# Softmax normalisation of the attention probabilities divided between GpSimd and VectorE, with one completion semaphore per engine

A Trainium2 kernel in raw Bass, reviewed for correctness before it was run.

## The reference

~~~python
import math
import jax
import jax.numpy as jnp
from jax import lax
import numpy as np
D_MODEL = 1024
BATCH = 1
SEQ = 256
DEPTH = 1
DEC_BATCH = 1
DEC_SEQ = 1024
PAST_LEN = 128
HEAD_DIM = 64
A_HEADS = 8
A_KV_HEADS = 2
A_GROUP = A_HEADS // A_KV_HEADS
B_HEADS = 8
B_KV_HEADS = 2
B_GROUP = B_HEADS // B_KV_HEADS
A_WIDTH = A_HEADS * HEAD_DIM
B_WIDTH = B_HEADS * HEAD_DIM
KV_A_WIDTH = A_KV_HEADS * HEAD_DIM
KV_B_WIDTH = B_KV_HEADS * HEAD_DIM
Q_BLOCK = 128
WINDOW = 128
GRID_W = 64
ROPE_THETA = 10000.0
AXIS_DIM = HEAD_DIM // 2
N_BUCKETS = 32
MAX_DISTANCE = 128
N_EXPERTS = 16
CAPACITY_FACTOR = 2
D_FF = 2048
N_MOD = 6
EPS = 1e-6
NEG_INF = -1e30
SPLIT_POINTS = (
    A_WIDTH,
    A_WIDTH + KV_A_WIDTH,
    A_WIDTH + 2 * KV_A_WIDTH,
    A_WIDTH + 2 * KV_A_WIDTH + B_WIDTH,
    A_WIDTH + 2 * KV_A_WIDTH + B_WIDTH + KV_B_WIDTH,
    A_WIDTH + 2 * KV_A_WIDTH + B_WIDTH + 2 * KV_B_WIDTH,
    A_WIDTH + 2 * KV_A_WIDTH + B_WIDTH + 2 * KV_B_WIDTH + D_MODEL,
)
IN_COLS = A_WIDTH + 2 * KV_A_WIDTH + B_WIDTH + 2 * KV_B_WIDTH + 2 * D_MODEL
kernel_name = "hybrid_bidir_encoder_ec_moe"
def rms_norm(x, g):
    xf = x.astype(jnp.float32)
    y = xf * lax.rsqrt(jnp.mean(xf * xf, axis=-1, keepdims=True) + EPS)
    return (y * g.astype(jnp.float32)).astype(x.dtype)
def axial_angles(n_tokens):
    rows = n_tokens // GRID_W
    row_pos = jnp.repeat(jnp.arange(rows, dtype=jnp.float32), GRID_W)
    col_pos = jnp.tile(jnp.arange(GRID_W, dtype=jnp.float32), rows)
    inv_freq = ROPE_THETA ** (-jnp.arange(0, AXIS_DIM, 2, dtype=jnp.float32) / AXIS_DIM)
    return row_pos[:, None] * inv_freq, col_pos[:, None] * inv_freq
def rotate_axis(x, ang):
    xf = x.astype(jnp.float32)
    x1, x2 = jnp.split(xf, 2, axis=-1)
    cos = jnp.cos(ang)[None, :, None, :]
    sin = jnp.sin(ang)[None, :, None, :]
    return jnp.concatenate([x1 * cos - x2 * sin, x2 * cos + x1 * sin], axis=-1).astype(x.dtype)
def axial_rope(x, ang_r, ang_c):
    return jnp.concatenate([rotate_axis(x[..., :AXIS_DIM], ang_r),
                            rotate_axis(x[..., AXIS_DIM:], ang_c)], axis=-1)
def t5_bucket(rel):
    half = N_BUCKETS // 2
    max_exact = half // 2
    base = (rel > 0).astype(jnp.int32) * half
    n = jnp.abs(rel)
    large = max_exact + (jnp.log(jnp.maximum(n, 1).astype(jnp.float32) / max_exact)
                         / math.log(MAX_DISTANCE / max_exact) * (half - max_exact)).astype(jnp.int32)
    large = jnp.minimum(large, half - 1)
    return base + jnp.where(n < max_exact, n, large)
def global_attention(q, k, v):
    b, s = q.shape[0], q.shape[1]
    nb = s // Q_BLOCK
    qb = q.reshape(b, nb, Q_BLOCK, A_KV_HEADS, A_GROUP, HEAD_DIM).transpose(1, 0, 2, 3, 4, 5)
    def one_block(qi):
        logits = jnp.einsum('bqkgd,bskd->bkgqs', qi, k, preferred_element_type=jnp.float32)
        p = jax.nn.softmax(logits, axis=-1)
        return jnp.einsum('bkgqs,bskd->bqkgd', p.astype(v.dtype), v)
    o = lax.map(one_block, qb)
    return o.transpose(1, 0, 2, 3, 4, 5).reshape(b, s, A_WIDTH)
def window_attention(q, k, v, rel_bias, sink):
    b, s = q.shape[0], q.shape[1]
    nb = s // Q_BLOCK
    nside = WINDOW // Q_BLOCK
    span = Q_BLOCK + 2 * WINDOW
    pad = ((0, 0), (WINDOW, WINDOW), (0, 0), (0, 0))
    kblk = jnp.pad(k, pad).reshape(b, nb + 2 * nside, Q_BLOCK, B_KV_HEADS, HEAD_DIM)
    vblk = jnp.pad(v, pad).reshape(b, nb + 2 * nside, Q_BLOCK, B_KV_HEADS, HEAD_DIM)
    kw = jnp.concatenate([kblk[:, j:j + nb] for j in range(2 * nside + 1)], axis=2)
    vw = jnp.concatenate([vblk[:, j:j + nb] for j in range(2 * nside + 1)], axis=2)
    qb = q.reshape(b, nb, Q_BLOCK, B_KV_HEADS, B_GROUP, HEAD_DIM)
    logits = jnp.einsum('bnqkgd,bnskd->bnkgqs', qb, kw, preferred_element_type=jnp.float32)
    qpos = jnp.arange(Q_BLOCK)
    spos = jnp.arange(span)
    rel = spos[None, :] - WINDOW - qpos[:, None]
    band = jnp.abs(rel) <= WINDOW
    kabs = jnp.arange(nb)[:, None] * Q_BLOCK - WINDOW + spos[None, :]
    inside = (kabs >= 0) & (kabs < s)
    mask = band[None, :, :] & inside[:, None, :]
    bias = rel_bias.astype(jnp.float32)[t5_bucket(rel)]
    bias = bias.transpose(2, 0, 1).reshape(B_KV_HEADS, B_GROUP, Q_BLOCK, span)
    logits = jnp.where(mask[None, :, None, None], logits + bias, NEG_INF)
    sink_l = sink.astype(jnp.float32).reshape(B_KV_HEADS, B_GROUP)[:, :, None, None]
    m = jnp.maximum(jnp.max(logits, axis=-1, keepdims=True), sink_l)
    p = jnp.exp(logits - m)
    p = p / (jnp.sum(p, axis=-1, keepdims=True) + jnp.exp(sink_l - m))
    o = jnp.einsum('bnkgqs,bnskd->bnqkgd', p.astype(v.dtype), vw)
    return o.reshape(b, s, B_WIDTH)
def expert_choice_moe(h, w_router, w_e_gate, w_e_up, w_e_down):
    b, s, d = h.shape
    n = b * s
    cap = CAPACITY_FACTOR * n // N_EXPERTS
    t = h.reshape(n, d)
    aff = jax.nn.softmax(jnp.einsum('nd,de->ne', t, w_router, preferred_element_type=jnp.float32), axis=-1)
    g, idx = lax.top_k(aff.T, cap)
    xe = t[idx]
    hid = jax.nn.silu(jnp.einsum('ecd,edf->ecf', xe, w_e_gate)) * jnp.einsum('ecd,edf->ecf', xe, w_e_up)
    ye = jnp.einsum('ecf,efd->ecd', hid, w_e_down) * g[..., None].astype(h.dtype)
    out = jnp.zeros((n, d), ye.dtype).at[idx.reshape(-1)].add(ye.reshape(-1, d))
    return out.reshape(b, s, d)
def encoder_layer(x, c, ang_r, ang_c, w_ada, b_ada, norm1_g, w_in, q_norm_g, k_norm_g, sink,
                  w_branch_a, w_branch_b, w_out, norm2_g, w_router, w_e_gate, w_e_up, w_e_down, rel_bias):
    b, s = x.shape[0], x.shape[1]
    mod = (jax.nn.silu(c) @ w_ada + b_ada)[:, None, :]
    sh1, sc1, gt1, sh2, sc2, gt2 = jnp.split(mod, N_MOD, axis=-1)
    h = rms_norm(x, norm1_g) * (1 + sc1) + sh1
    qa, ka, va, qb, kb, vb, ga, gb = jnp.split(h @ w_in, SPLIT_POINTS, axis=-1)
    qa = axial_rope(rms_norm(qa.reshape(b, s, A_HEADS, HEAD_DIM), q_norm_g), ang_r, ang_c) * (HEAD_DIM ** -0.5)
    ka = axial_rope(rms_norm(ka.reshape(b, s, A_KV_HEADS, HEAD_DIM), k_norm_g), ang_r, ang_c)
    oa = global_attention(qa, ka, va.reshape(b, s, A_KV_HEADS, HEAD_DIM)) @ w_branch_a
    ob = window_attention(qb.reshape(b, s, B_HEADS, HEAD_DIM) * (HEAD_DIM ** -0.5),
                          kb.reshape(b, s, B_KV_HEADS, HEAD_DIM),
                          vb.reshape(b, s, B_KV_HEADS, HEAD_DIM), rel_bias, sink) @ w_branch_b
    merged = jax.nn.sigmoid(ga) * oa + jax.nn.sigmoid(gb) * ob
    x = x + gt1 * (merged @ w_out)
    h2 = rms_norm(x, norm2_g) * (1 + sc2) + sh2
    x = x + gt2 * expert_choice_moe(h2, w_router, w_e_gate, w_e_up, w_e_down)
    return x
def setup_inputs(seed: int = 0) -> dict:
    key = jax.random.key(seed)
    ks = jax.random.split(key, 24)
    def nrm(k, shape, scale):
        return jax.random.normal(k, shape, jnp.float32) * scale
    def gain(k, shape):
        return 1.0 + 0.02 * jax.random.normal(k, shape, jnp.float32)
    return {
        "x_prompt": nrm(ks[0], (BATCH, SEQ, D_MODEL), 1.0),
        "x_sample": nrm(ks[1], (DEC_BATCH, DEC_SEQ, D_MODEL), 1.0),
        "c_prompt": nrm(ks[2], (BATCH, D_MODEL), 1.0),
        "c_sample": nrm(ks[3], (DEC_BATCH, D_MODEL), 1.0),
        "w_ada": nrm(ks[4], (DEPTH, D_MODEL, N_MOD * D_MODEL), 0.5 * D_MODEL ** -0.5),
        "b_ada": nrm(ks[5], (DEPTH, N_MOD * D_MODEL), 0.01),
        "norm1_g": gain(ks[6], (DEPTH, D_MODEL)),
        "w_in": nrm(ks[7], (DEPTH, D_MODEL, IN_COLS), D_MODEL ** -0.5),
        "q_norm_g": gain(ks[8], (DEPTH, HEAD_DIM)),
        "k_norm_g": gain(ks[9], (DEPTH, HEAD_DIM)),
        "sink": nrm(ks[10], (DEPTH, B_HEADS), 0.5),
        "w_branch_a": nrm(ks[11], (DEPTH, A_WIDTH, D_MODEL), A_WIDTH ** -0.5),
        "w_branch_b": nrm(ks[12], (DEPTH, B_WIDTH, D_MODEL), B_WIDTH ** -0.5),
        "w_out": nrm(ks[13], (DEPTH, D_MODEL, D_MODEL), D_MODEL ** -0.5),
        "norm2_g": gain(ks[14], (DEPTH, D_MODEL)),
        "w_router": nrm(ks[15], (DEPTH, D_MODEL, N_EXPERTS), D_MODEL ** -0.5),
        "w_e_gate": nrm(ks[16], (DEPTH, N_EXPERTS, D_MODEL, D_FF), D_MODEL ** -0.5),
        "w_e_up": nrm(ks[17], (DEPTH, N_EXPERTS, D_MODEL, D_FF), D_MODEL ** -0.5),
        "w_e_down": nrm(ks[18], (DEPTH, N_EXPERTS, D_FF, D_MODEL), D_FF ** -0.5),
        "rel_bias": nrm(ks[19], (N_BUCKETS, B_HEADS), 0.5),
        "norm_f_g": gain(ks[20], (D_MODEL,)),
    }
def reference(x_prompt, x_sample, c_prompt, c_sample, w_ada, b_ada, norm1_g, w_in, q_norm_g, k_norm_g,
              sink, w_branch_a, w_branch_b, w_out, norm2_g, w_router, w_e_gate, w_e_up, w_e_down,
              rel_bias, norm_f_g):
    def trunk(x, c):
        ang_r, ang_c = axial_angles(x.shape[1])
        for l in range(DEPTH):
            x = encoder_layer(x, c, ang_r, ang_c, w_ada[l], b_ada[l], norm1_g[l], w_in[l], q_norm_g[l],
                              k_norm_g[l], sink[l], w_branch_a[l], w_branch_b[l], w_out[l], norm2_g[l],
                              w_router[l], w_e_gate[l], w_e_up[l], w_e_down[l], rel_bias)
        return rms_norm(x, norm_f_g)
    y_prompt = trunk(x_prompt, c_prompt)
    y_sample = trunk(x_sample, c_sample)
    return (y_prompt, y_sample)
_drawn_inputs = setup_inputs
def setup_inputs(seed=0):
    import zlib
    import numpy as np
    out = dict(_drawn_inputs(seed))
    spreads = {}
    factors = {'b_ada': 8.0,
     'norm1_g': 8.0,
     'q_norm_g': 8.0,
     'k_norm_g': 8.0,
     'sink': 8.0,
     'norm2_g': 8.0,
     'rel_bias': 5.213,
     'norm_f_g': 2.952}
    for name, (base, spread) in spreads.items():
        noise = np.random.default_rng([zlib.crc32(name.encode()), seed]).standard_normal(out[name].shape)
        drawn = base * np.exp(spread * noise) if base else spread * noise
        out[name] = jnp.asarray(drawn.astype(out[name].dtype))
    for name, factor in factors.items():
        out[name] = (out[name] * factor).astype(out[name].dtype)
    return out
~~~

## The kernel before

This version passed the check below.

Parts that the change does not touch are left out, as marked.

~~~python
from contextlib import ExitStack
import numpy as np
import concourse.bass as bass
from concourse import mybir
F32 = mybir.dt.float32
BF16 = mybir.dt.bfloat16
U32 = mybir.dt.uint32
ALU = mybir.AluOpType
ACT = mybir.ActivationFunctionType
AX = mybir.AxisListType
P = 128
D = 1024
KD = D // P
SEQ, DEC = 256, 1024
TOK = SEQ + DEC
NT = TOK // P
PT_TILES = SEQ // P
HD = 64
NPAIR = 4
QKV = 1536
WIN = 128
N_BUCKETS, MAX_DISTANCE = 32, 128
GRID_W, THETA = 64, 10000.0
NE = 16
CAP_S, CAP_P = 2 * DEC // NE, 2 * SEQ // NE
SLOTS = CAP_S + CAP_P
FF = 2048
KF = FF // P
EPS = 1e-6
NEG = -1e30
RELW = 511
CH = 4096
# ... lines 33 to 132 left out
def encoder(nc, x_p, x_s, c_p, c_s, w_ada, b_ada, n1g, w_in, qg, kg, sink, w_ba, w_bb, w_out, n2g, w_router,
            w_gate, w_up, w_down, rel_bias, nfg, rope_c, rope_s, onehot, y_p, y_s):
    items = attention_items()
    NI = len(items)
# ... lines 137 to 145 left out
    acc_d = [nc.dram_tensor("acc_prompt", [SEQ, D], F32).ap(), nc.dram_tensor("acc_sample", [DEC, D], F32).ap()]
    xn_d = [nc.dram_tensor("xn_prompt", [SEQ, D], F32).ap(), nc.dram_tensor("xn_sample", [DEC, D], F32).ap()]
    brow_d = nc.dram_tensor("bias_rows", [P * 8 * RELW + 8], F32)
# ... lines 149 to 152 left out
    with ExitStack() as ctx:
        def sb(name, shape, dt=F32):
            return ctx.enter_context(nc.sbuf_tensor(name, shape, dt))
        def sem(name):
            return ctx.enter_context(nc.semaphore(name))
# ... lines 158 to 176 left out
        V = at(25600, 2, NT, P)
# ... lines 178 to 195 left out
        PT = at(R3 + 2 * CH, 2, 2, 8, P)
# ... lines 197 to 202 left out
        MW = 3 * KD * P
# ... lines 204 to 215 left out
        B = 8 * CH
# ... lines 217 to 242 left out
        relc = sb("relc", [32, 8])
        st = sb("st", [P, 4, 2, 8])
        rs = sb("rs", [P, 2, 8])
        qs = sb("qs", [P, 5, 10])
# ... lines 247 to 253 left out
        idx = [sb("idx_p", [CAP_P, NE], U32), sb("idx_s", [CAP_S, NE], U32)]
        gv = [sb("gv_p", [CAP_P, NE]), sb("gv_s", [CAP_S, NE])]
        gidx = [sb("gidx_p", [CAP_P, 1], U32), sb("gidx_s", [CAP_S, 1], U32)]
        sidx = [sb("sidx_p", [CAP_P, 1], U32), sb("sidx_s", [CAP_S, 1], U32)]
        ps = ctx.enter_context(nc.psum_tensor("ps", [P, 8, 512], F32))
        small_in, table_in = sem("small_in"), sem("table_in")
        ada_in = [sem(f"ada_in{n}") for n in range(6)]
        win_in = sem("win_in")
        x_in = [sem(f"x_in{n}") for n in range(2)]
        bias_out, bias_in = sem("bias_out"), sem("bias_in")
        const = sem("const")
        relb_ready = sem("relb_ready")
        kz_zero = sem("kz_zero")
        t_done = sem("t_done")
        t_free = [sem(f"t_free{n}") for n in range(3)]
        cs_ready = sem("cs_ready")
        modrow_ready, mod_ready = sem("modrow_ready"), sem("mod_ready")
        brow_ready = sem("brow_ready")
        chain = sem("chain")
        ssq = sem("ssq")
        rms_in, rms_sqrt = sem("rms_in"), sem("rms_sqrt")
        xn_ready = sem("xn_ready")
        g_done, g_free = sem("g_done"), [sem(f"g_free{n}") for n in range(5)]
        q_in, q_sqrt, qf_ready = sem("q_in"), sem("q_sqrt"), sem("qf_ready")
        s_done, nm_ready, e_done, es_done = sem("s_done"), sem("nm_ready"), sem("e_done"), sem("es_done")
        b_done = sem("b_done")
        rinv_ready = sem("rinv_ready")
        pn_ready = sem("pn_ready")
        pv_done, o_done = sem("pv_done"), sem("o_done")
        dg_ready, gt_ready = sem("dg_ready"), sem("gt_ready")
        o_hi, hs_hi, hs_done, ws_hi, ws_done = sem("o_hi"), sem("hs_hi"), sem("hs_done"), sem("ws_hi"), sem("ws_done")
        mw_in, wo_in = [sem("mw_in0"), sem("mw_in1")], [sem("wo_in0"), sem("wo_in1")]
        m_done, sig_ready, mm_ready, merged_ready = sem("m_done"), sem("sig_ready"), sem("mm_ready"), sem("merged_ready")
        out_done, out_free = sem("out_done"), sem("out_free")
        xo_in = [sem("xo_in0"), sem("xo_in1")]
        x1_ready, xn2_ready = sem("x1_ready"), sem("xn2_ready")
        x1_out, xn2_out = [sem("x1_out0"), sem("x1_out1")], [sem("xn2_out0"), sem("xn2_out1")]
        r_done, rmax, rexp, aff_ready = sem("r_done"), sem("rmax"), sem("rexp"), sem("aff_ready")
        topk_ready, idx_ready = sem("topk_ready"), sem("idx_ready")
        w_ld = [sem(f"w_ld{n}") for n in range(3)]
        hi_done, lo_done = sem("hi_done"), sem("lo_done")
        prod_done, hid_done = sem("prod_done"), sem("hid_done")
        xe_mod = sem("xe_mod")
        nf_in = sem("nf_in")
        cidx, high = sem("cidx"), sem("high")
        gat = [sem("gat_p"), sem("gat_s")]
        sca = [sem("sca_p"), sem("sca_s")]
        xe_done, xe_ready = sem("xe_done"), sem("xe_ready")
        gu_done, sil_done = sem("gu_done"), sem("sil_done")
        dn_done, yT_done = sem("dn_done"), sem("yT_done")
        yt_done, ye_done, gated = sem("yt_done"), sem("ye_done"), sem("gated")
        f_in = [sem(f"f_in{n}") for n in range(NT)]
        f_ss, f_v, f_sq, y_ready, y_out = sem("f_ss"), sem("f_v"), sem("f_sq"), sem("y_ready"), sem("y_out")
        def bank_of(n):
            return 5 + n % 3
        def stage_half(h):
            return at(stage[h // 2 % 3] + CH // 2 * (h % 2), CH // 2)
        def split_half(h):
            parts = half_words(split[h // 2 % 6], 2, CH)
            return [parts[:, n, CH // 2 * (h % 2):CH // 2 * (h % 2 + 1)] for n in range(2)]
        AHEAD = 8
        xe_groups = [(0, 3), (3, 6), (6, 8)]
        n_exp = lambda i, hh: 2 * i + hh + 1
        def probs(i, hh):
            w = len(items[i][3]) * P
            return (Pb[:, i % 2, hh] if items[i][0] == 0 else PbB[:, i % 4, hh])[:, 0:w]
        n_add = lambda i, hh: 2 * sum(1 for x in items[:i] if x[0] == 1) + hh + 1
        block = ctx.enter_context(nc.Block())
        @block.sync
        def _(sp):
            rows = [(0, 8, c_p[0].rearrange("(r p) -> r p", p=P)), (8, 8, c_s[0].rearrange("(r p) -> r p", p=P)),
                    (16, 48, b_ada[0].rearrange("(r p) -> r p", p=P)),
                    (64, 8, n1g[0].rearrange("(r p) -> r p", p=P)), (72, 8, n2g[0].rearrange("(r p) -> r p", p=P))]
            for r, n, src in rows:
                sp.dma_start(vec[r:r + n, :], src).then_inc(small_in, 16)
            sp.dma_start(relc[:], rel_bias).then_inc(small_in, 16)
            sp.dma_start(oneh, onehot).then_inc(small_in, 16)
            for t in range(2):
                sp.dma_start(xt[:, t], token_rows(x_d, t)).then_inc(x_in[t], 16)
            for c in range(4):
                sp.dma_start(at(ada_slot[c], KD, 512), ada_v[:, :, c * 512:(c + 1) * 512]).then_inc(ada_in[c], 16)
            sp.dma_start(gains[:, 0], qg[0].partition_broadcast(P)).then_inc(table_in, 16)
            sp.dma_start(gains[:, 1], kg[0].partition_broadcast(P)).then_inc(table_in, 16)
            sp.dma_start(snk[:], sink[0].partition_broadcast(P)).then_inc(table_in, 16)
            sp.dma_start(tabs[:, 0], rope_c).then_inc(table_in, 16)
            sp.dma_start(tabs[:, 1], rope_s).then_inc(table_in, 16)
            sp.dma_start(tabs[:, 2], rope_c).then_inc(table_in, 16)
            sp.dma_start(tabs[:, 3], rope_s).then_inc(table_in, 16)
            for k in range(3):
                a, b = [(0, 3), (3, 6), (6, 8)][k]
                sp.dma_start(wr[:, a:b, :], w_router[0].rearrange("(k p) e -> p k e", p=P)[:, a:b, :])\
# ... lines 345 to 385 left out
            def load_chunk(e, c):
                dst = at(stage[c % 3], KD, 512) if c < 8 else at(stage[c % 3], KF, 256)
                sp.dma_start(dst, chunk_src(e, c)).then_inc(w_ld[c % 3], 16)
            for t in range(2):
# ... lines 390 to 397 left out
            def load_after(e, c):
# ... lines 399 to 403 left out
                if c < 9:
                    load_chunk(e, c + 3)
                else:
                    load_chunk(e + 1, c - 9)
            with sp.Fori(0, NE - 1) as e:
# ... lines 409 to 418 left out
            for t in range(NT):
                sp.wait_ge(y_ready, t + 1)
                sp.dma_start(token_rows(y_d, t), finy[:, t]).then_inc(y_out, 16)
            sp.wait_ge(y_out, 16 * NT)
        @block.gpsimd
        def _(gp):
            gp.memset(ident[:], 0.0).then_inc(const, 1)
            gp.memset(sel[:], 0.0).then_inc(const, 1)
            gp.memset(ones[:], 1.0).then_inc(const, 1)
            gp.memset(cS[:], 0.0).then_inc(const, 1)
            gp.wait_ge(const, 4)
            gp.affine_select(out=ident[:], in_=ident[:], compare_op=ALU.not_equal, fill=1.0, base=0,
                             pattern=[[-1, P]], channel_multiplier=1).then_inc(const, 1)
            for q in range(4):
                gp.affine_select(out=sel[:], in_=sel[:], compare_op=ALU.not_equal, fill=1.0, base=-32 * q,
                                 pattern=[[-1, 2]], channel_multiplier=1).then_inc(const, 1)
                gp.wait_ge(const, 6 + q)
            for s in steps:
                k = s[0]
                if k == "G" and s[1] == 0:
                    gp.wait_ge(bias_out, 16)
                    gp.wait_ge(t_done, job_at[(("AC", 3), 0)] + 1)
                    gp.memset(kz, 0.0).then_inc(kz_zero, 1)
                if k == "R":
                    i = s[1]
                    w = len(items[i][3]) * P
                    for hh in range(2):
                        gp.wait_ge(rinv_ready, 2 * i + hh + 1)
                        p_ = probs(i, hh)
                        gp.tensor_scalar(p_, p_, st[:, i % 4, hh, 3:4], None, ALU.mult).then_inc(pn_ready, 1)
                if k == "M":
                    n = (s[1] * 3 + s[2])
                    w = 256 if s[2] == 2 else 512
                    gp.wait_ge(mm_ready, n + 1)
                    gp.tensor_tensor(merged[:, s[1], s[2] * 512:s[2] * 512 + w], sig[:, n % 2, 0, 0:w],
                                     sig[:, n % 2, 1, 0:w], ALU.add).then_inc(merged_ready, 1)
                if k in ("XO",):
                    t = s[1]
                    gp.wait_ge(xn2_ready, t + 1)
                    gp.dma_start(token_rows(xn_d, t), xn2[:, t % 2]).then_inc(xn2_out[t % 2], 16)
                    gp.dma_start(token_rows(acc_d, t), x1[:, t % 2]).then_inc(x1_out[t % 2], 16)
            def gather():
                for b, dst in ((1, xeS), (0, xeP)):
                    gp.indirect_dma_start(out=dst, out_offset=None, in_=xn_d[b],
                                          in_offset=bass.IndirectOffsetOnAxis(ap=gidx[b][:, 0:1], axis=0))\
                        .then_inc(gat[b], 16)
            def gate(n=None):
                if n is not None:
                    gp.wait_ge(gated, n)
                gp.tensor_tensor(spare[:, 0:1], ones[:, 0:1], ones[:, 1:2], ALU.add).then_inc(gated, 1)
            def split_rows(mods, highs):
                for n, (d0, d1) in enumerate(xe_groups):
                    gp.wait_ge(xe_mod, mods + n + 1)
                    gp.tensor_tensor(xeT[:, 0, d0:d1], xe32[:, d0:d1],
                                     ones[:, 0:d1 - d0].unsqueeze(2).to_broadcast([P, d1 - d0, SLOTS]), ALU.mult).then_inc(high, 1)
                    gp.wait_ge(high, highs + n + 1)
                    gp.tensor_tensor(xeT[:, 1, d0:d1], xe32[:, d0:d1], xeT[:, 0, d0:d1], ALU.subtract)\
                        .then_inc(xe_ready, 1)
            def split_hidden(e, f):
                gp.wait_ge(prod_done, 16 * e + f + 1)
                gp.tensor_tensor(hidT[:, 0, f], hid32[:, f % 4], ones[:, 0:1].to_broadcast([P, SLOTS]), ALU.mult).then_inc(high, 1)
                gp.wait_ge(high, 19 * e + f + 4)
                gp.tensor_tensor(hidT[:, 1, f], hid32[:, f % 4], hidT[:, 0, f], ALU.subtract).then_inc(hid_done, 1)
# ... lines 482 to 495 left out
            def expert_pool(e, last):
# ... lines 497 to 520 left out
                for b, src in ((1, yeS), (0, yeP)):
                    gp.indirect_dma_start(out=acc_d[b], out_offset=bass.IndirectOffsetOnAxis(ap=sidx[b][:, 0:1], axis=0),
                                          in_=src, in_offset=None, compute_op=ALU.add).then_inc(sca[b], 16)
                gp.wait_ge(sca[0], 16 * e + 16)
                gp.wait_ge(sca[1], 16 * e + 16)
# ... lines 526 to 530 left out
        def _(ac):
# ... lines 532 to 539 left out
            for s in steps:
# ... lines 541 to 550 left out
                if k == "AR":
                    c = s[1]
                    b, free = job(s)
                    if c >= 2:
                        ac.wait_ge(t_done, job_at[(("AC", c - 2), 0)] + 1)
                    ac.activation((modrow0 if c < 4 else modrow1)[:, c % 2], b, ACT.Copy).then_inc(modrow_ready, 1)
                if k == "XP":
                    t = s[1]
# ... lines 559 to 564 left out
                if k == "G":
# ... lines 566 to 569 left out
                    for c in range(3):
# ... lines 571 to 573 left out
                        if c:
                            v0 = 128 if c == 1 else 384
                            if t == 0:
                                ac.wait_ge(kz_zero, 1)
# ... lines 578 to 592 left out
                if k == "Q":
                    t = s[1]
                    for br in range(2):
                        b, free = job(s, br)
                        ac.activation(qT[:, br, :, t * P:(t + 1) * P], b.rearrange("p (j q) -> p j q", j=NPAIR),
                                      ACT.Copy, scale=1.0 if br == 0 else HD ** -0.5).then_inc(free, 1)
                if k == "S":
                    i = s[1]
                    br, j, qt, kts = items[i]
                    w = len(kts) * P
                    for hh in range(2):
# ... lines 604 to 607 left out
                        ac.activation(p_, src, ACT.Exp, bias=st[:, i % 4, hh, 0:1],
                                      accum_out=st[:, i % 4, hh, 1:2]).then_inc(e_done, 1)
                        if br:
                            ac.activation(st[:, i % 4, hh, 2:3], snk[:, h:h + 1], ACT.Exp,
                                          bias=st[:, i % 4, hh, 0:1]).then_inc(es_done, 1)
                if k == "T":
                    i = s[1]
# ... lines 615 to 690 left out
        def _(ve):
# ... lines 692 to 704 left out
            def norm_in(n):
                ve.wait_ge(ssq, n + 1)
                t = n % NT
                ve.tensor_scalar(rs[:, t % 2, 1:2], rs[:, t % 2, 0:1], 1.0 / D, EPS, ALU.mult, ALU.add).then_inc(rms_in, 1)
                ve.wait_ge(rms_sqrt, n + 1)
                link(ve.reciprocal(rs[:, t % 2, 3:4], rs[:, t % 2, 2:3]))
# ... lines 711 to 733 left out
            for s in steps:
# ... lines 735 to 749 left out
                if k == "tab":
                    ve.wait_ge(table_in, 16 * 10)
                    link(ve.tensor_scalar(nsnk[:], snk[:], -1.0, None, ALU.mult))
                    for n in range(2):
                        for x in range(8):
                            tc_, ts_ = tabs[:, 2 * n, x], tabs[:, 2 * n + 1, x]
                            ve.tensor_tensor(tc_, tc_, gains[:, n], ALU.mult)
                            for a in range(2):
                                ins = ve.tensor_tensor(
                                    ts_.rearrange("p (u a v) -> p u a v", u=2, a=2)[:, :, a],
                                    ts_.rearrange("p (u a v) -> p u a v", u=2, a=2)[:, :, a],
                                    gains[:, n].rearrange("p (u a v) -> p u a v", u=2, a=2)[:, :, 1 - a], ALU.mult)
                    link(ins)
                    link(ve.tensor_scalar(tabs[:, 0:2], tabs[:, 0:2], HD ** -0.5, None, ALU.mult))
                if k == "XP":
                    t = s[1]
                    norm_in(t)
                    ve.tensor_scalar(xn[:, t % 2], xt[:, t % 2], rs[:, t % 2, 3:4], None, ALU.mult).then_inc(xn_ready, 1)
                if k == "X":
                    t = s[1]
                    modulate(s, lambda kk: hT[:, kk, t * P:(t + 1) * P], A1, 0, group_of(t))
                if k == "N":
                    t = s[1]
                    for c in range(3):
                        n = 3 * t + c
                        ve.wait_ge(g_free[n % 5], n // 5 + 1)
                    rope_t = (t if t < PT_TILES else t - PT_TILES)
                    r10 = raw[:, 0:640].rearrange("p (h d) -> p h d", h=10)
                    link(ve.tensor_tensor(sq, r10, r10, ALU.mult))
                    link(ve.tensor_reduce(qs[:, 0], sq, AX.X, ALU.add))
                    ve.tensor_scalar(qs[:, 1], qs[:, 0], 1.0 / HD, EPS, ALU.mult, ALU.add).then_inc(q_in, 1)
                    ve.wait_ge(q_sqrt, t + 1)
                    link(ve.reciprocal(qs[:, 3], qs[:, 2]))
                    link(ve.tensor_tensor(qs[:, 4], qs[:, 3], qs[:, 3], ALU.mult))
                    link(ve.tensor_tensor(qs[:, 4], qs[:, 4], qs[:, 1], ALU.mult))
                    link(ve.tensor_scalar(qs[:, 4], qs[:, 4], -0.5, 1.5, ALU.mult, ALU.add))
                    link(ve.tensor_tensor(qs[:, 3], qs[:, 3], qs[:, 4], ALU.mult))
                    link(ve.tensor_tensor(sq, r10, qs[:, 3].unsqueeze(2).to_broadcast([P, 10, HD]), ALU.mult))
                    out = qf[:, t % 2]
                    for n, (a, z) in enumerate(((0, 8), (8, 10))):
                        tc_ = tabs[:, 2 * n, rope_t]
                        ve.tensor_tensor(r10[:, a:z], sq[:, a:z], tc_.unsqueeze(1).to_broadcast([P, z - a, HD]), ALU.mult)
                        for hf in range(2):
                            for u in range(2):
                                o1 = u * 32 + hf * 16
                                o2 = u * 32 + (1 - hf) * 16
                                ins = ve.tensor_tensor(
                                    t2[:, a:z, o1:o1 + 16], sq[:, a:z, o2:o2 + 16],
                                    tabs[:, 2 * n + 1, rope_t, o1:o1 + 16].unsqueeze(1).to_broadcast([P, z - a, 16]),
                                    ALU.mult)
                    link(ins)
                    ve.tensor_tensor(out[:, 0:8].rearrange("p (j v) d -> p v j d", v=2),
# ... lines 802 to 814 left out
                if k == "S":
                    i = s[1]
                    br, j, qt, kts = items[i]
                    w = len(kts) * P
                    for hh in range(2):
                        h = j + 4 * hh
                        ve.wait_ge(s_done, 2 * i + hh + 1)
                        src = ps[:, 2 * hh:2 * hh + 2].rearrange("p a b -> p (a b)")[:, 0:w]
                        nm = st[:, i % 4, hh, 0:1]
                        if br == 0:
                            ve.tensor_reduce(nm, src, AX.X, ALU.max, negate=True).then_inc(nm_ready, 1)
                        else:
                            ve.wait_ge(bias_in, 16)
                            b0 = (kts[0] - qt + 1) * P
                            p_ = probs(i, hh)
                            ve.tensor_tensor(p_, src, biasm[:, h, b0:b0 + w], ALU.add).then_inc(b_done, 1)
                            ve.wait_ge(b_done, n_add(i, hh))
                            link(ve.tensor_reduce(nm, p_, AX.X, ALU.max, negate=True))
                            ve.tensor_tensor(nm, nm, nsnk[:, h:h + 1], ALU.min).then_inc(nm_ready, 1)
                if k == "R":
                    i = s[1]
                    br = items[i][0]
                    for hh in range(2):
                        ve.wait_ge(e_done, 2 * i + hh + 1)
                        f = st[:, i % 4, hh]
                        den = f[:, 1:2]
                        if br:
                            ve.wait_ge(es_done, n_add(i, hh))
                            link(ve.tensor_tensor(den, f[:, 1:2], f[:, 2:3], ALU.add))
                        ve.reciprocal(f[:, 3:4], den).then_inc(rinv_ready, 1)
                if k == "T":
                    i = s[1]
                    kts = items[i][3]
                    for a in range(0, len(kts), 4):
                        n = min(4, len(kts) - a)
                        b, free = job(s, (0, a))
                        ve.tensor_copy(PT[:, i % 2, 0, a:a + n, :], b[:, 0:n * P].rearrange("p (n q) -> p n q", n=n))\
                            .then_inc(free, 1)
                if k == "PV":
                    br, j, qt, kts = items[s[1]]
                    ve.wait_ge(o_hi, s[1] + 1)
                    o = oT[:, NPAIR * br + j, qt]
                    ve.tensor_tensor(o[:, P:2 * P], ps[:, 4, 0:P], o[:, 0:P], ALU.subtract).then_inc(o_done, 1)
                if k == "HS":
                    a, z = 512 * s[1], min(512 * s[1] + 512, TOK)
                    ve.wait_ge(hs_hi, s[1] + 1)
                    ve.tensor_tensor(hTs[:, KD:2 * KD, a:z], hT[:, :, a:z], hTs[:, 0:KD, a:z], ALU.subtract)\
                        .then_inc(hs_done, 1)
                if k == "WS":
                    m = s[1]
                    ve.wait_ge(ws_hi, m + 1)
                    w = half_words(mws[m % 2], 2, MW)
                    ve.tensor_tensor(w[:, 1], at(mw, MW), w[:, 0], ALU.subtract).then_inc(ws_done, 1)
                if k == "GT":
                    n = s[1]
                    if n % 4 >= 2:
                        ve.wait_ge(t_done, job_at[(("GT", n - 2), 0)] + 1)
                    m0, g = (16, 40)[n // 4], (n // 2) % 2
                    for q in range(4):
                        mm = m0 + (n % 2) * 4 + q
                        ins = ve.tensor_scalar(dg[:, n % 2, q, :], ident[:], modT[:, mm, g:g + 1], None, ALU.mult)
                    ins.then_inc(dg_ready, 1)
                if k == "M":
                    n = s[1] * 3 + s[2]
                    w = 256 if s[2] == 2 else 512
                    for b in range(2):
                        ve.wait_ge(sig_ready, 2 * n + 2)
                        x = sig[:, n % 2, b, 0:w]
                        ins = ve.tensor_tensor(x, x, ps[:, 4 * (n % 2) + 2 + b, 0:w], ALU.mult)
                    ins.then_inc(mm_ready, 1)
                if k == "XO":
# ... lines 886 to 891 left out
                    o = ps[:, 2 * (t % 2):2 * (t % 2) + 2].rearrange("p a b -> p (a b)")
                    ve.tensor_tensor(x1[:, t % 2], o, gt1b[:, g], ALU.mult).then_inc(out_free, 1)
                    ve.wait_ge(out_free, t + 1)
                    ve.tensor_tensor(x1[:, t % 2], x1[:, t % 2], xo[:, t % 2], ALU.add).then_inc(x1_ready, 1)
                    norm_in(NT + t)
                    ve.tensor_scalar(xn2[:, t % 2], x1[:, t % 2], rs[:, t % 2, 3:4], None, ALU.mult).then_inc(xn2_ready, 1)
                if k == "X2":
                    t = s[1]
                    modulate(s, lambda kk: h2T[t % 2][:, kk, :], A2, 24, group_of(t))
                if k == "RT":
                    t = s[1]
# ... lines 903 to 905 left out
                    link(ve.reciprocal(rst[:, t % 2, 2:3], rst[:, t % 2, 1:2]))
                    ve.tensor_scalar(af[:, t % 2], lg[:, t % 2], rst[:, t % 2, 2:3], None, ALU.mult).then_inc(aff_ready, 1)
                if k == "AT":
                    t = s[1]
                    b, free = job(s)
                    if t < PT_TILES:
                        dst = affP[:, t * P:(t + 1) * P]
                    else:
                        dst = affS[:, (t - PT_TILES) * P:(t - PT_TILES + 1) * P]
                    link(ve.tensor_copy(dst, b[0:NE, 0:P]))
                    ve.engine_nop().then_inc(free, 1)
                if k == "K":
                    topk(s[1], affP[:] if s[1] == 0 else affS)
                if k == "I":
                    for n in range(4):
                        b, free = job(s, n)
                        g, what = n // 2, n % 2
                        c = (CAP_P, CAP_S)[g]
                        dst = gv[g][:] if what else idx[g][:, 0:NE]
                        ve.tensor_copy(dst, b[0:c, 0:NE]).then_inc(idx_ready, 1)
            def modulate_rows(n0):
                for n, (d0, d1) in enumerate(xe_groups):
                    ve.wait_ge(xe_done, n0 + n + 1)
                    for d in range(d0, d1):
                        o = (d - d0) * SLOTS
                        for g, a, z in ((1, 0, CAP_S), (0, CAP_S, SLOTS)):
                            ins = ve.tensor_scalar(xe32[:, d, a:z], ps[:, 5 + n, o + a:o + z], A2[:, d, g:g + 1],
                                                   modT[:, 24 + d, g:g + 1], ALU.mult, ALU.add)
                    ins.then_inc(xe_mod, 1)
            modulate_rows(0)
            ve.memset(rst[:, 0, 0:1], 0.0).then_inc(ye_done, 1)
            ve.wait_ge(lo_done, AHEAD)
            def expert_vec(e, last):
                for u in range(KF + KD):
                    h = u + AHEAD
                    if not (last and h >= 24):
                        ve.wait_ge(hi_done, 24 * e + h + 1)
                        hi, lo = split_half(h)
                        ve.tensor_tensor(lo, stage_half(h), hi, ALU.subtract).then_inc(lo_done, 1)
                    if u < KF:
                        ve.wait_ge(sil_done, 16 * e + u + 1)
                        if u >= 4:
                            ve.wait_ge(hid_done, 16 * e + u - 3)
                        ve.tensor_tensor(hid32[:, u % 4], sil[:, u % 2], ps[:, u % 3, SLOTS:2 * SLOTS], ALU.mult)\
                            .then_inc(prod_done, 1)
                    if u == KF + KD // 2 and not last:
                        modulate_rows(3 * e + 3)
                ve.wait_ge(gated, 5 * e + (2 if last else 4))
                for n, (g, half, bank) in enumerate(((1, 0, 3), (1, 1, 4), (0, 0, 5), (0, 1, 6))):
                    c = (CAP_P, CAP_S)[g]
                    ve.wait_ge(yt_done, 4 * e + n + 1)
                    ve.scalar_tensor_tensor(out=(yeP, yeS)[g][0:c, half * 512:half * 512 + 512], in0=ps[0:c, bank],
                                            scalar=gv[g][:, bass.ds(e, 1)], in1=gt2b[0:c, g, half * 512:half * 512 + 512],
                                            op0=ALU.mult, op1=ALU.mult).then_inc(ye_done, 1)
            with ve.Fori(0, NE - 1) as e:
                expert_vec(e, False)
            expert_vec(NE - 1, True)
            ve.wait_ge(nf_in, 16)
            for t in range(NT):
                ve.wait_ge(f_ss, t + 1)
                ve.tensor_scalar(rs[:, t % 2, 5:6], rs[:, t % 2, 4:5], 1.0 / D, EPS, ALU.mult, ALU.add).then_inc(f_v, 1)
                ve.wait_ge(f_sq, t + 1)
                link(ve.reciprocal(rs[:, t % 2, 7:8], rs[:, t % 2, 6:7]))
                ve.scalar_tensor_tensor(out=finy[:, t], in0=fin[:, t], scalar=rs[:, t % 2, 7:8], in1=nfb,
                                        op0=ALU.mult, op1=ALU.mult).then_inc(y_ready, 1)
        @block.tensor
        def _(pe):
            freed = {}
            uses = [0, 0, 0]
            for n, (s, _) in enumerate(jobs):
# ... lines 976 to 983 left out
                elif s[0] == "I":
                    freed[n] = (idx_ready, jobs[n][1] + 1)
                else:
                    uses[n % 3] += 1
                    freed[n] = (t_free[n % 3], uses[n % 3])
# ... lines 989 to 1003 left out
            for s in steps:
# ... lines 1005 to 1018 left out
                if k == "AR":
                    c = s[1]
                    b = bank(s)
                    if c == 0:
                        pe.wait_ge(cs_ready, 1)
                    pe.wait_ge(ada_in[c] if c < 4 else ada_in[4 + c % 2], 16 if c < 4 else 16 * (c // 2 - 1))
                    wv = at(ada_slot[c], KD, 512)
                    for kk in range(KD):
# ... lines 1027 to 1030 left out
                if k == "AC":
# ... lines 1032 to 1034 left out
                    pe.wait_ge(const, 9)
                    mr = (modrow0 if c < 4 else modrow1)[:, c % 2]
                    for q in range(4):
                        ins = pe.matmul(b[:, 2 * q:2 * q + 2], mr[:, q * P:(q + 1) * P], sel[:], start=(q == 0), stop=True,
                                        skip_group_check=True)
                    ins.then_inc(t_done, 1)
                if k in ("X", "X2"):
                    t = s[1]
                    pe.wait_ge(xn_ready if k == "X" else xn2_ready, t + 1)
                    src = (xn if k == "X" else xn2)[:, t % 2]
                    for half in range(2):
                        b = bank(s, half)
# ... lines 1047 to 1076 left out
                    ins.then_inc(t_done, 1)
                    b = bank(s, 2)
                    pe.transpose(b[:, 0:P], f[:, 8:10, :], ident[:])
                    pe.transpose(b[:, P:2 * P], raw[:, 1280:1408], ident[:]).then_inc(t_done, 1)
                if k == "S":
                    i = s[1]
                    br, j, qt, kts = items[i]
                    k0, w = kts[0] * P, len(kts) * P
                    if i == 0:
                        drained()
                        for n in range(3 * NT - 5, 3 * NT):
                            pe.wait_ge(g_free[n % 5], n // 5 + 1)
                    for hh in range(2):
                        if i >= 1:
                            if items[i - 1][0] == 0:
                                pe.wait_ge(e_done, n_exp(i - 1, hh))
                            else:
                                pe.wait_ge(b_done, n_add(i - 1, hh))
                        for a in range(0, w, 512):
                            z = min(a + 512, w)
                            ins = pe.matmul(ps[:, 2 * hh + a // 512, 0:z - a], qT[:, br, j, qt * P:(qt + 1) * P],
                                            kz[:, br, hh, k0 + a:k0 + z], start=True, stop=True)
                        ins.then_inc(s_done, 1)
                if k == "T":
                    i = s[1]
                    kts = items[i][3]
                    for hh in range(2):
                        pe.wait_ge(pn_ready, 2 * i + hh + 1)
                        for a in range(0, len(kts), 4):
                            n = min(4, len(kts) - a)
                            b = bank(s, (hh, a))
                            for q in range(n):
                                ins = pe.transpose(b[:, q * P:(q + 1) * P], probs(i, hh)[:, (a + q) * P:(a + q + 1) * P],
                                                   ident[:])
                            ins.then_inc(t_done, 1)
                if k == "PV":
                    i = s[1]
                    br, j, qt, kts = items[i]
                    for job in t_jobs(("T", i), items):
                        pe.wait_ge(*freed[job_at[job]])
                    if i >= 1:
                        pe.wait_ge(o_done, i)
                    for n, kt in enumerate(kts):
                        for hh in range(2):
                            ins = pe.matmul(ps[hh * 64:hh * 64 + 64, 4, 0:P], V[:, br, kt, hh * 64:hh * 64 + 64],
                                            PT[:, i % 2, hh, n, :], start=(n == 0), stop=(n == len(kts) - 1),
                                            tile_position=(0, 64 * hh))
                    ins.then_inc(pv_done, 1)
                if k == "GT":
                    b = bank(s)
                    pe.wait_ge(dg_ready, s[1] + 1)
                    for q in range(4):
                        ins = pe.matmul(b[:, q * P:(q + 1) * P], ones[:], dg[:, s[1] % 2, q, :], start=(q == 0), stop=True,
                                        skip_group_check=True)
                    ins.then_inc(t_done, 1)
                if k == "M":
                    m, c = s[1], s[2]
                    n = m * 3 + c
                    w = 256 if c == 2 else 512
                    if n == 0:
                        drained()
# ... lines 1138 to 1190 left out
                if k == "I":
                    pe.wait_ge(topk_ready, 2)
                    for n in range(4):
                        b = bank(s, n)
                        g, what = n // 2, n % 2
                        c = (CAP_P, CAP_S)[g]
                        pe.transpose(b[0:c, 0:NE], (top if what else tif)[g][:], ident[0:NE, 0:NE]).then_inc(t_done, 1)
            def xe_transposes():
                for b3 in range(3):
# ... lines 1200 to 1254 left out
_INS = ["x_prompt", "x_sample", "c_prompt", "c_sample", "w_ada", "b_ada", "norm1_g", "w_in", "q_norm_g", "k_norm_g",
        "sink", "w_branch_a", "w_branch_b", "w_out", "norm2_g", "w_router", "w_e_gate", "w_e_up", "w_e_down",
        "rel_bias", "norm_f_g"]
def kernel(**inputs):
# ... lines 1259 to 1263 left out
    for name, a in [(n, inputs[n]) for n in _INS] + [("rope_c", cos), ("rope_s", sin), ("onehot", bucket_onehot())]:
        a = np.ascontiguousarray(a)
        arrays[name] = a
        args.append(nc.dram_tensor(name, a.shape, mybir.dt.from_np(a.dtype), kind="ExternalInput").ap())
    for name, shape in (("y_prompt", (1, SEQ, D)), ("y_sample", (1, DEC, D))):
        args.append(nc.dram_tensor(name, shape, F32, kind="ExternalOutput").ap())
# ... lines 1270 to 1273 left out
~~~

## The change

The in-place multiplication of each probability tile by its reciprocal row sum ran entirely on GpSimd. The change moves the second head of every global-attention item to VectorE, while GpSimd keeps the first head and all window-attention tiles. The single counter `pn_ready` becomes `pn_pool` and `pn_vec`, and TensorE chooses the counter and target through `by_vec` and `n_norm` before it transposes a tile. The aim is to let the two heads of a global item be normalised at the same time.

~~~diff
--- before.py
+++ after.py
@@ -277,9 +277,9 @@
         q_in, q_sqrt, qf_ready = sem("q_in"), sem("q_sqrt"), sem("qf_ready")
         s_done, nm_ready, e_done, es_done = sem("s_done"), sem("nm_ready"), sem("e_done"), sem("es_done")
         b_done = sem("b_done")
         rinv_ready = sem("rinv_ready")
-        pn_ready = sem("pn_ready")
+        pn_pool, pn_vec = sem("pn_pool"), sem("pn_vec")
         pv_done, o_done = sem("pv_done"), sem("o_done")
         dg_ready, gt_ready = sem("dg_ready"), sem("gt_ready")
         o_hi, hs_hi, hs_done, ws_hi, ws_done = sem("o_hi"), sem("hs_hi"), sem("hs_done"), sem("ws_hi"), sem("ws_done")
         mw_in, wo_in = [sem("mw_in0"), sem("mw_in1")], [sem("wo_in0"), sem("wo_in1")]
@@ -313,8 +313,11 @@
             return [parts[:, n, CH // 2 * (h % 2):CH // 2 * (h % 2 + 1)] for n in range(2)]
         AHEAD = 8
         xe_groups = [(0, 3), (3, 6), (6, 8)]
         n_exp = lambda i, hh: 2 * i + hh + 1
+        by_vec = lambda i, hh: items[i][0] == 0 and hh == 1
+        n_norm = lambda i, hh: sum(by_vec(x, y) == by_vec(i, hh) for x in range(i + 1) for y in range(2)
+                                   if (x, y) <= (i, hh))
         def probs(i, hh):
             w = len(items[i][3]) * P
             return (Pb[:, i % 2, hh] if items[i][0] == 0 else PbB[:, i % 4, hh])[:, 0:w]
         n_add = lambda i, hh: 2 * sum(1 for x in items[:i] if x[0] == 1) + hh + 1
@@ -442,11 +445,13 @@
                 if k == "R":
                     i = s[1]
                     w = len(items[i][3]) * P
                     for hh in range(2):
+                        if by_vec(i, hh):
+                            continue
                         gp.wait_ge(rinv_ready, 2 * i + hh + 1)
                         p_ = probs(i, hh)
-                        gp.tensor_scalar(p_, p_, st[:, i % 4, hh, 3:4], None, ALU.mult).then_inc(pn_ready, 1)
+                        gp.tensor_scalar(p_, p_, st[:, i % 4, hh, 3:4], None, ALU.mult).then_inc(pn_pool, 1)
                 if k == "M":
                     n = (s[1] * 3 + s[2])
                     w = 256 if s[2] == 2 else 512
                     gp.wait_ge(mm_ready, n + 1)
@@ -841,8 +846,12 @@
                         if br:
                             ve.wait_ge(es_done, n_add(i, hh))
                             link(ve.tensor_tensor(den, f[:, 1:2], f[:, 2:3], ALU.add))
                         ve.reciprocal(f[:, 3:4], den).then_inc(rinv_ready, 1)
+                        if by_vec(i, hh):
+                            p_ = probs(i, hh)
+                            ve.wait_ge(rinv_ready, 2 * i + hh + 1)
+                            ve.tensor_scalar(p_, p_, f[:, 3:4], None, ALU.mult).then_inc(pn_vec, 1)
                 if k == "T":
                     i = s[1]
                     kts = items[i][3]
                     for a in range(0, len(kts), 4):
@@ -1100,9 +1109,9 @@
                 if k == "T":
                     i = s[1]
                     kts = items[i][3]
                     for hh in range(2):
-                        pe.wait_ge(pn_ready, 2 * i + hh + 1)
+                        pe.wait_ge(pn_vec if by_vec(i, hh) else pn_pool, n_norm(i, hh))
                         for a in range(0, len(kts), 4):
                             n = min(4, len(kts) - a)
                             b = bank(s, (hh, a))
                             for q in range(n):
~~~

## The check

The check is the build for the chip, then a run in the instruction-level simulator with its race detector on. The run must end, and the outputs must be finite and agree with the reference within bounds. The ways it can end:

A. it passes
B. a data race: two accesses to the same memory (SBUF, PSUM or DRAM) that nothing orders, a PSUM bank conflict among them
C. a semaphore race: a wait that different increments can meet, or an increment or clear that is not ordered with a wait and can change what the wait sees
D. deadlock or hang: instructions wait on each other for ever, whether the build finds the cycle, the simulator stops, or the run times out
E. NaN or inf turns up in an output or on the way
F. wrong values: finite, but they differ from the reference by more than the check allows
G. a read of memory that was never written or still holds another tile's data, or an access out of bounds
H. the build refuses the kernel: no space, an operand or instruction that the hardware rules do not allow, or a check of the builder such as low-precision accumulation
I. the chip stops the program with an error

## The review, before the run

**Counts on the new semaphores.** `pn_pool` is incremented only by GpSimd and `pn_vec` only by VectorE, each in the order of the R steps. `n_norm(i, hh)` counts the pairs up to and including `(i, hh)` that belong to the same engine.
- Two leading global items give (0,0) pool 1, (0,1) vec 1, (1,0) pool 2, (1,1) vec 2.
- A window item then adds two to the pool count and none to the vector count.
- GpSimd's `continue` and VectorE's `if by_vec(i, hh)` use the same predicate, so every pair has exactly one producer. The formula holds whichever branch comes first in `items`.
- The tuple test `(x, y) <= (i, hh)` is lexicographic, and the sum of booleans is a plain integer.

**Read after write on VectorE.** `f[:, 3:4]` is written by the reciprocal and read at once as a pointer scalar. The Trainium skill's page "VectorE: DVE Perf Modes" says the pipeline drain does not make this safe without a semaphore. The code supplies one: `ve.wait_ge(rinv_ready, 2 * i + hh + 1)`. The reciprocals increment `rinv_ready` once per pair, so that value is met only when this pair's reciprocal is complete.

**Probability tile, ScalarE to VectorE.** The exp writes `p_` and its row sum and increments `e_done`. The R step already runs `ve.wait_ge(e_done, 2 * i + hh + 1)` before the reciprocal, which also covers the new read of `p_`. For a global item, VectorE does not write `p_` in the S step.

**Probability tile, VectorE to TensorE.** The transposes of head 1 wait on `pn_vec` at the exact count. Head 0 waits on `pn_pool`. GpSimd touches `Pb[:, i % 2, 0]` and VectorE touches `Pb[:, i % 2, 1]`, so the concurrent writes are disjoint.

**Reuse of `Pb`.** Item i+2 overwrites the slot of item i. The visible order is normalise, `pn_vec`, transposes T(i), a later S(i+2) on TensorE, `s_done`, `nm_ready`, exp. This relies on T(i) preceding S(i+2) in `steps`, as the earlier version did. Later users of the region that are ordered behind the transposes remain ordered behind VectorE's write.

**Reuse of `st`.** Slot `i % 4` returns four items later. GpSimd's remaining reads are covered by TensorE's `pn_pool` waits. VectorE's own read precedes its later reciprocal in program order and through the T-to-S chain.

**Deadlock.** The VectorE R step gains one wait, on an increment that the same engine issued just before it. GpSimd skips `(i, 1)` and next waits for a higher `rinv_ready`, which VectorE reaches without GpSimd's help. No cycle is added.

**Operands and numerics.** The VectorE call has the same form as the GpSimd one, with a `[P, 1]` pointer scalar and everything starting at partition 0. Input and output are the identical pattern. The overlap hazard that the same page gives for the two-port mode concerns partial overlap, so this in-place form is safe. The product is unchanged.

**Shared port.** The Trainium skill's page "SBUF — State Buffer" describes an exclusive lock between VectorE in a two-port mode and GpSimd. That can lose some of the hoped-for overlap, but it only costs time.

**Build.** `by_vec` and `n_norm` are defined before the block bodies, and `items` is in scope. One more semaphore stays under the 256 on the core, of which some are reserved. All shown uses of `pn_ready` are replaced. A use in an omitted line would be a name error, but the natural consumer is the T step on TensorE, which is converted.

**Least trusted place.** The pairing of `n_norm` with the split producers deserves the least trust, together with the `Pb` reuse that depends on the omitted step order. The first works out with numbers. The second is no weaker than before, because VectorE's write sits ahead of the same transposes.

Chances: A 0.93, B 0.02, C 0.01, D 0.01, E 0.003, F 0.01, G 0.004, H 0.01, I 0.003.

Forecast: A.

## The result

The version passed the check.

## Which parts matter

Each of these was run through the same check:

- the change without its part at lines 845 to 845 (from `if k == "T":`) of the kernel before: deadlocked ("DeadlockException: Deadlock detected! / simulate(): machine quiescent with 41 timeline(s) still parked — deadlock: /   core 0 I-103: parked on SemWait { wait: SyncWait { sync_type: semaphore, id: 116, ant_name: Some("t_done"), wait_mode: sem_ge_imm, wait_value: Some(112), wait_reg: None }, receive_overhead_ns: 0 }")

## Why

The change splits one ordered chain of producers in two, so the main question is whether each tile still has exactly one producer and whether its consumer waits for that one.

**Producer and consumer agree.** GpSimd skips a pair with `if by_vec(i, hh): continue`, VectorE takes it with `if by_vec(i, hh):`, and TensorE selects with `pn_vec if by_vec(i, hh) else pn_pool`. One predicate decides all three. The run with the inserted VectorE block left out shows what a missing producer does. With that block gone, GpSimd still skips head 1 of every global item and nothing shown increments `pn_vec`. In code order, TensorE's wait on `pn_vec` in the T step stands before that head's transposes, whose last instruction increments `t_done`. TensorE is therefore held at `pn_vec`, and users of later transposes are held at `t_done`. The tool names one waiter on `t_done`, at value 112. That TensorE is parked on `pn_vec` is read from the code and not printed in the message.

**The counts.** `n_norm` counts only pairs of the same engine. Two leading global items would give pool 1, vec 1, pool 2, vec 2, and a window item adds two to the pool count only. Keeping the old target `2 * i + hh + 1` on `pn_pool` would ask for 3 at pair (1, 0), when only two pool increments had been produced for that point. Such a wait is either never met or met by a later tile (not run).

**One semaphore per engine.** Had both engines kept incrementing `pn_ready`, VectorE could have finished (i, 1) before GpSimd finished (i, 0). The count would then reach `2 * i + 1` while head 0 was still being written (not run). With `pn_pool` and `pn_vec` apart, each counter is raised by one engine in program order.

**The scalar just written.** `ve.reciprocal(f[:, 3:4], den)` is followed by a multiplication that reads `f[:, 3:4]`. Between them stands `ve.wait_ge(rinv_ready, 2 * i + hh + 1)`. The reciprocals raise `rinv_ready` once per pair, so this value includes the current one. A target smaller by one would already be met by the previous pair and would leave the read unordered (not run).

**The tile itself.** The exponential increments `e_done`, and VectorE has waited for `2 * i + hh + 1` on it before its R step touches the tile. The two engines write `Pb[:, i % 2, 0]` and `Pb[:, i % 2, 1]`, which are disjoint. TensorE reads head 1 only after `pn_vec`. The multiplication has the same form as GpSimd's, and the run found the outputs within bounds.

**Reuse.** Item i+2, if it is global too, returns to the same `Pb` slot. VectorE's write lies ahead of the transposes of item i, through `pn_vec`, so whatever ordered those transposes before the next exponential also orders the new write. That relies on the order of `steps`, which is in an omitted part. The pass with the race detector found no violation there.

**Not settled.** Only the whole VectorE block was removed. No run removes the inner `rinv_ready` wait or alters `n_norm`, so the need for each rests on the code. No run gives a time, so whether the split is faster is open.

## On a chip

The pass shows values and ordering in the simulator, but nothing shown ran on a chip, so the gain in time is open. The Trainium skill's page "SBUF — State Buffer" says that VectorE in a two-port mode and GpSimd hold their shared port pair exclusively, so the two heads may partly take turns. The ordering itself rests on semaphore waits in the code.

## The review in hindsight

The forecast of A was right. Two of its steps bear on the changed lines most directly: the check that "every pair has exactly one producer", and the check that the scalar read straight after the reciprocal is covered by `ve.wait_ge(rinv_ready, 2 * i + hh + 1)`. The run without the VectorE block bears out the first, because a pair without a producer stops the kernel.

One sentence is too loose. The review says that VectorE reaches a higher `rinv_ready` "without GpSimd's help". For later items this is not so. A later exponential needs its S step on TensorE, and TensorE's earlier T steps need GpSimd's `pn_pool` increments. The conclusion still stands, because the increments needed are ones GpSimd has already issued or can issue before its next wait. The sounder argument is that the dependencies the change adds point to earlier work, given an order of `steps` (omitted) that puts R before T for each item.

The review rightly marked the `Pb` reuse as depending on the omitted order of `steps`, and argued that the new write is ordered by the same transposes as the old one.

## What to carry to other kernels

When work on one chain of tiles is divided between engines, check that the producer that skips, the producer that takes over and the consumer all use the same predicate: here, removing the new producer alone ended in a deadlock. Give each engine its own counter and recount the targets per engine. When the moved instruction reads a scalar that its new engine has just written, look for a semaphore wait between the two, since program order on VectorE does not make that read safe.
